# A change to a kernel

A Trainium2 kernel in raw Bass. Each change is traced through the code before it is run; then its result is given, and at the end why.

## The inputs

From the reference program:

~~~python
D_MODEL = 1024
BATCH = 1
SEQ = 1024
DEPTH = 1
N_MIXERS = 2
N_SB_LAYERS = (DEPTH + N_MIXERS - 1) // N_MIXERS
N_NSA_LAYERS = DEPTH // N_MIXERS
N_HEADS = 16
HEAD_DIM = 64
MIX_WIDTH = N_HEADS * HEAD_DIM
N_KV_HEADS = 4
GROUP = N_HEADS // N_KV_HEADS
SB_IN = 3 * MIX_WIDTH
NSA_IN = MIX_WIDTH + 6 * N_KV_HEADS * HEAD_DIM + 3 * N_HEADS
D_FF = ((8 * D_MODEL + 2) // 3 + 255) // 256 * 256
PLE_DIM = 256
Q_BLOCK = 128
REL_BUCKETS = 32
REL_MAX_DIST = 128
CMP_LEN = 32
CMP_STRIDE = 16
CMP_HIDDEN = 256
SEL_LEN = 64
SEL_TOPK = 16
WINDOW = 512
FORCED_SCORE = 100.0
EPS = 1e-6
_first_inputs = first_inputs
_narrow_inputs = first_inputs
EXPAND = 2
D_INNER = EXPAND * D_MODEL
D_CONV = D_INNER // 2
D_RET = D_INNER - D_CONV
RET_HEADS = 4
RET_QK_DIM = 256
RET_V_DIM = D_RET // RET_HEADS
CONV_WIDTH = 31
CHUNK = 128
ROPE_BASE = 10000.0
NORM_EPS = 1e-6
N_IN = 3 * D_CONV + 2 * RET_HEADS * RET_QK_DIM + 2 * D_RET
_first_inputs_2 = second_inputs
CHUNK_3 = 64
def setup_inputs(seed=0):
    out = dict(first_inputs(seed))
    for name, value in second_inputs(seed + 1).items():
        if name != "x":
            out[name + "_2"] = value
    for name, value in third_inputs(seed + 2).items():
        if name != "x":
            out[name + "_3"] = value
    return out
def setup_inputs(seed=0):
    import zlib
    import numpy as np
    out = dict(_drawn_inputs(seed))
    spreads = {}
    factors = {'conv_b_3': 2.71, 'ple_norm_w_3': 4.004}
    for name, (base, spread) in spreads.items():
        noise = np.random.default_rng([zlib.crc32(name.encode()), seed]).standard_normal(out[name].shape)
        drawn = base * np.exp(spread * noise) if base else spread * noise
        out[name] = __import__('jax').numpy.asarray(drawn.astype(out[name].dtype))
    for name, factor in factors.items():
        out[name] = (out[name] * factor).astype(out[name].dtype)
    return out
~~~

## The kernel

This version passes the check below. Parts that the changes do not touch are left out, as marked.

~~~python
from contextlib import ExitStack
import numpy as np
import concourse.bass as bass
from concourse import mybir
P = 128
D = 1024
KT = D // P
T = 1024
HALF = T // 2
F32 = mybir.dt.float32
F32R = mybir.dt.float32r
ACT = mybir.ActivationFunctionType
# ... lines 13 to 21 left out
RET_HEADS, RET_DIM = 4, 256
CHUNKS = T // P
# ... lines 24 to 61 left out
def pair_unit(m, th, paired=True):
# ... lines 63 to 97 left out
RET_ORDER = [("v", 0)] + [x for hd in range(RET_HEADS) for x in
                          [("qk", hd)] + ([("v", hd + 1)] if hd + 1 < RET_HEADS else []) + [("out", hd)]]
# ... lines 100 to 110 left out
RET_SPAN = 256
RET_SPANS = T // RET_SPAN
# ... lines 113 to 157 left out
MATS = ["ident", "after", "upto", "ones", "span_end"]
# ... lines 159 to 171 left out
def squares_added(name, k):
# ... lines 173 to 198 left out
def build(nc, ins, out, last=None):
# ... lines 200 to 203 left out
    ctx = ExitStack()
    with ctx:
        sems = {}
        def S(name):
            if name not in sems:
                sems[name] = ctx.enter_context(nc.semaphore(name))
            return sems[name]
        def sb(name, shape, dt=F32, stack=ctx):
            return stack.enter_context(nc.sbuf_tensor(name, shape, dt))
        def dram(name, shape):
            return nc.dram_tensor(name, shape, F32, kind="Internal").ap()
        banks = [ctx.enter_context(nc.psum_tensor(f"bank{b}", [P, 512], F32)) for b in range(2)]
        with ExitStack() as st:
# ... lines 217 to 220 left out
        mod = sb("mod", [P, 24])
        modg = sb("modg", [P, KT])
        eps = sb("eps", [P, 1])
        with ExitStack() as st:
            own_key = sb("own_key", [P, T], mybir.dt.bfloat16, st)
        dt = sb("dt", [P, CHUNKS, SSD_HEADS])
        da = sb("da", [P, CHUNKS, SSD_HEADS])
        msum = sb("msum", [P, 2 * P])
        with ExitStack() as st:
            rv = sb("rv", [P, 6, CHUNKS], F32, st)
            gs = sb("gs", [P, 2, 2, KT], F32, st)
            gg = sb("gg", [P, KT], F32, st)
# ... lines 233 to 238 stand in the diff
        h = sb("h", [P, KT, T])
        xh = sb("xh", [P, KT, T], F32R)
        xl = sb("xl", [P, KT, T], F32R)
        raw = sb("raw", [P, 2, KT, P])
        wh = sb("wh", [P, 2, KT, P], F32R)
        wl = sb("wl", [P, 2, KT, P], F32R)
        M = {name: mats[:, i, :] for i, name in enumerate(MATS)}
# ... lines 246 to 250 left out
        with ExitStack() as st:
# ... lines 252 to 255 left out
        with ExitStack() as st:
# ... lines 257 to 259 left out
            vtok = sb("vtok", [P, 2, CHUNKS, 2 * P], F32, st)
# ... lines 261 to 264 left out
        with ExitStack() as st:
# ... lines 266 to 270 left out
        with ExitStack() as st:
            pad_mod = sb("pad_mod", [P, 20 * T], F32, st)
            rawm = sb("rawm", [P, KT, 2 * P], F32, st)
        with ExitStack() as st:
# ... lines 275 to 281 left out
        with ExitStack() as st:
# ... lines 283 to 289 left out
        with ExitStack() as st:
            pad_8 = sb("pad_glu", [P, 4 * T], F32, st)
            sv = sb("sv", [P, 2, 2, T], F32, st)
        with ExitStack() as st:
            tabs = sb("tabs", [P, 4, T], F32, st)
            qr = sb("qr", [P, 2, T], F32, st)
            kr = sb("kr", [P, 2, T], F32, st)
            vt = sb("vt", [P, CHUNKS, 2 * P], F32, st)
            ot = sb("ot", [P, 2, T], F32, st)
# ... lines 299 to 304 left out
        with ExitStack() as st:
# ... lines 306 to 311 left out
        with ExitStack() as st:
# ... lines 313 to 325 left out
            dec = sb("dec", [P, 3, CHUNKS, SSD_HEADS], F32, st)
        s5 = h[:, :, :].rearrange("p k t -> p (k t)").rearrange("p (c q b) -> p c q b", c=2, q=S5_PAIRS)
        with ExitStack() as st:
# ... lines 329 to 343 left out
        with ExitStack() as st:
# ... lines 345 to 348 left out
        with ExitStack() as st:
# ... lines 350 to 384 left out
        def ret_unit(kind, hd):
            return units("ret") + RET_UNIT[kind, hd]
# ... lines 387 to 392 left out
        def evicted(eng, unit):
            eng.wait_ge(S(f"bank_free{unit.b % 2}"), unit.half(1))
# ... lines 395 to 513 left out
        def _(pe):
# ... lines 515 to 627 left out
            def norm_sum_wide(name, k):
                last_added = ADDED_TILES[name] - 1
                if k == last_added:
                    pe.wait_ge(S("norm_added"), squares_added(name, k))
# ... lines 632 to 636 left out
                    mm = nc.tensor.matmul(banks[NORM_BANK.get(name, 2) + th][:, :], M["ones"],
                                          x[:, th * HALF:(th + 1) * HALF], start=k == last_added, stop=k == KT - 1)
                    if th or k == KT - 1:
                        mm.then_inc(S("norm_summed"), 1)
            def norm_sum(name, k):
# ... lines 642 to 648 left out
                ones = M["ones"][:, 0:1]
                if k == last_added > 0:
                    pe.wait_ge(S("norm_added"), squares_added(name, k))
# ... lines 652 to 688 left out
                    mm = nc.tensor.matmul(banks[6][:, m:m + 1], msum[:, m * P:(m + 1) * P], M["ones"][:, 0:1],
                                          start=m == 0, stop=True, skip_group_check=True)
# ... lines 691 to 727 left out
            def scores(g, c):
# ... lines 729 to 732 left out
                for th in range(2):
                    evicted(pe, units("attn") + (last_unit - 1 + th))
                for a in range(2):
# ... lines 736 to 738 left out
                    rows = slice(a * HEAD_DIM, (a + 1) * HEAD_DIM)
# ... lines 740 to 742 left out
            def turn_weights(g, c):
                if c not in parts(g):
                    return
                for a in range(2):
# ... lines 747 to 750 left out
                    for q in range(part_width(g, c) // P):
                        s = c * HALF + q * P
                        mm = nc.tensor.transpose(banks[6 + n % 2][:, q * P:(q + 1) * P], ab[:, g % 2, a, s:s + P],
                                                 M["ident"])
                    mm.then_inc(S("at_full"), 1)
            def values(g):
# ... lines 757 to 759 left out
                if i == 0:
                    for u in range(4):
                        evicted(pe, a_unit(("v", j // 2, u)))
                pe.wait_ge(S("at_ready"), parts_before(g + 1))
                t = slice(i % 4 * P, (i % 4 + 1) * P)
                for s in range(i + 1):
                    keys = slice(0, P - 1 if s == i else P)
                    for a in range(2):
                        rows = slice(a * HEAD_DIM, (a + 1) * HEAD_DIM)
# ... lines 769 to 852 left out
                        tile_x(units("conv", i) + 2 * m, panels("conv", i) + m)
                pe.wait_ge(S("h_kept"), 2 * KT)
            def ret_v(hd, half):
                unit, panel = ret_unit("v", hd), ret_panel("v", hd)
                for u in (2 * half, 2 * half + 1):
                    v_unit(unit + u, panel, u)
# ... lines 859 to 866 stand in the diff
                def span(c):
                    return slice(c * RET_SPAN, (c + 1) * RET_SPAN)
                def scores(c):
                    if c == 2:
                        pe.wait_ge(S("rope_done"), n * 8 + 8)
                    o = banks[4 + c % 2]
                    for j in range(2):
                        for k in range(2):
                            mm = nc.tensor.matmul(o[:, 256 * j:256 * j + RET_SPAN - j * P],
                                                  kr[:, k, (2 * c + j) * P:(2 * c + j + 1) * P],
                                                  qr[:, k, c * RET_SPAN + j * P:(c + 1) * RET_SPAN],
                                                  start=k == 0, stop=k == 1, skip_group_check=True)
                    mm.then_inc(S("ret_scores"), 1)
                def turn_keys(c):
                    for j in range(2):
                        for k in range(2):
                            mm = nc.tensor.transpose(banks[3][:, (2 * j + k) * P:(2 * j + k + 1) * P],
                                                     kr[:, k, (2 * c + j) * P:(2 * c + j + 1) * P], M["ident"])
# ... lines 885 to 890 stand in the diff
                    for j in range(2):
                        for m in range(2):
                            mm = nc.tensor.matmul(o[:, m * RET_SPAN + j * P:(m + 1) * RET_SPAN],
                                                  vt[:, 2 * c + j, m * P:(m + 1) * P],
                                                  pt[:, c % 2, 256 * j:256 * j + RET_SPAN - j * P],
                                                  start=j == 0 and m == 0, stop=c == 0 and j == 1,
# ... lines 897 to 899 left out
                def earlier_values(c):
                    pe.wait_ge(S("keys_state_kept"), kept(c - 1, 2))
                    for m in range(2):
                        for k in range(2):
                            mm = nc.tensor.matmul(banks[6 + c % 2][:, m * RET_SPAN:(m + 1) * RET_SPAN],
                                                  ret_state[:, k * RET_DIM + m * P:k * RET_DIM + (m + 1) * P],
                                                  qr[:, k, span(c)], start=False, stop=k == 1, skip_group_check=True)
                    mm.then_inc(S("ret_values"), 1)
                def state(c):
                    pe.wait_ge(S("keys_state_kept"), kept(c, 1))
                    for j in range(2):
                        for k in range(2):
                            mm = nc.tensor.matmul(banks[2][:, k * RET_DIM:(k + 1) * RET_DIM],
                                                  ktok[:, (2 * j + k) * P:(2 * j + k + 1) * P], vt[:, 2 * c + j, :],
                                                  start=c == 0 and j == 0 and k == 0, stop=c == RET_SPANS - 2 and j == 1,
# ... lines 915 to 919 left out
                for c in range(RET_SPANS):
                    values(c)
                    if c:
                        earlier_values(c)
                    if c + 1 < RET_SPANS:
                        state(c)
# ... lines 926 to 937 stand in the diff
                    pe.wait_ge(S("mean_acc"), KT)
# ... lines 939 to 950 stand in the diff
                out_two(ret_unit("out", n), ret_panel("out", n), rh, rl,
                        "conv_ln" if n == RET_HEADS - 1 else None,
                        second=lambda: pe.wait_ge(S("rl_ready"), n * 2 + 2), sums_at=KT - 1)
            if "ret" in run:
                for half in range(2):
                    ret_v(0, half)
                for n in range(RET_HEADS):
                    retention(n)
            def hidden_and_out(name, high, low, sem, norm, in_high=xh, in_low=xl, split=None):
                for kind, i in TURN_ORDER:
# ... lines 961 to 967 left out
                    else:
                        pe.wait_ge(S(sem), i * 4 + 4)
                        s = slice(2 * (i % 2), 2 * (i % 2) + 2)
# ... lines 971 to 976 left out
            if "s5_u" in run:
# ... lines 978 to 988 left out
                for th in range(2):
                    bank_free(units("dt") + th)
                    t = slice(th * HALF, (th + 1) * HALF)
# ... lines 992 to 998 left out
                def dt_turn():
                    for th in range(2):
                        evicted(pe, units("dt") + th)
                    for c in range(CHUNKS):
                        mm = nc.tensor.transpose(banks[2][:, c * SSD_HEADS:(c + 1) * SSD_HEADS],
                                                 dt_rows[:, c * P:(c + 1) * P], M["ident"][0:SSD_HEADS, 0:SSD_HEADS])
                    mm.then_inc(S("dt_step"), 1)
                def dec_sum():
                    pe.wait_ge(S("da_ready"), 1)
                    for r, name in enumerate(("upto", "after", "ones")):
                        mm = nc.tensor.matmul(banks[3][:, r * P:(r + 1) * P], M[name],
# ... lines 1010 to 1023 left out
            def ssd_turn_x(c):
                pe.wait_ge(S(f"f_in{c % 2}"), (c // 2 + 1) * 16)
                for q in range(8):
                    mm = nc.tensor.transpose(banks[q // 4][:, q % 4 * P:(q % 4 + 1) * P], f[:, c % 2, q, :], M["ident"])
                mm.then_inc(S("x_turned"), 1)
            def ssd_turn_b(c):
                if c:
                    pe.wait_ge(S("state_ready"), c + 1)
                for q in range(SSD_GROUPS):
                    mm = nc.tensor.transpose(banks[6][:, q * P:(q + 1) * P], f[:, c % 2, 8 + q, :], M["ident"])
# ... lines 1034 to 1039 left out
            def ssd_decays(c):
                pe.wait_ge(S("mt_ready"), c + 1)
                for q in range(4):
# ... lines 1043 to 1046 left out
                    nc.tensor.matmul(banks[seg_banks[q]][:, :], M["after"],
# ... lines 1048 to 1057 left out
            def ssd_intra(c):
                pe.wait_ge(S("w_masked"), c + 1)
                for hd in range(SSD_HEADS):
                    mm = nc.tensor.matmul(banks[2 + hd // 8][:, hd % 8 * SSD_P:(hd % 8 + 1) * SSD_P], lt[:, hd, :],
                                          xd[:, hd * SSD_P:(hd + 1) * SSD_P], start=False, stop=True,
# ... lines 1063 to 1082 left out
            def ssd_turn_y(c):
                pe.wait_ge(S("ys_ready"), c + 1)
                for q in range(8):
                    mm = nc.tensor.transpose(banks[2 + q // 4][:, q % 4 * P:(q % 4 + 1) * P],
                                             ys[:, q * P:(q + 1) * P], M["ident"])
# ... lines 1088 to 1092 left out
                    mm = nc.tensor.matmul(banks[7][:, :], M["ones"],
                                          sq2[:, :].rearrange("p (g m t) -> p g m t", g=SSD_GROUPS, m=2)[:, :, m, :],
                                          start=m == 0, stop=m == 1)
# ... lines 1096 to 1104 left out
            if "ssd_out" in run:
# ... lines 1106 to 1128 left out
                pe.wait_ge(S("ssd_low"), CHUNKS // 2)
# ... lines 1130 to 1132 left out
                pe.wait_ge(S("ssd_low"), CHUNKS)
# ... lines 1134 to 1145 left out
        def _(act):
# ... lines 1147 to 1151 left out
            def side_high(n):
                act.wait_ge(S("side_in"), 16 * n)
                A(ph[:, :, :], pf[:, :, :], ACT.Copy).then_inc(S("ph_ready"), 1)
            def norm_square(name, k, src=h, tile=None):
                tile = k if tile is None else tile
                if k == 0 and name in ADDED_TILES:
                    act.wait_ge(S("norm_low"), SPLIT0[name])
                    A(acc[:, :], src[:, tile, :], ACT.Square).then_inc(S("norm_square"), 1)
                    return
                added = ADDED_TILES.get(name, 0)
                if k >= 2 and 1 <= k - 2 < added:
                    act.wait_ge(S("norm_added"), squares_added(name, k - 2))
                elif k >= 2:
                    act.wait_ge(S("norm_summed"), SUMMED0[name] + max(k - 1 - max(added - 1, 0), 0))
                A(nb["sq"][:, k % 2, :], src[:, tile, :], ACT.Square).then_inc(S("norm_square"), 1)
# ... lines 1167 to 1201 left out
            def attn_take(key):
# ... lines 1203 to 1212 left out
                else:
# ... lines 1214 to 1216 left out
                    A(vtok[:, i % 2, 2 * u:2 * u + 2, :], banks[u % 2][:, :].rearrange("p (c n) -> p c n", n=2 * P),
                      ACT.Copy).then_inc(S(f"bank_free{u % 2}"), 1)
# ... lines 1219 to 1245 left out
            def take_turned(g, c):
# ... lines 1247 to 1251 left out
                for a in range(2):
                    n = parts_before(g, c) + a
                    act.wait_ge(S("at_full"), n + 1)
                    A(at_[:, a, c * HALF:c * HALF + w], banks[6 + n % 2][:, :w], ACT.Copy).then_inc(S("at_ready"), 1)
# ... lines 1256 to 1268 left out
            for g in range(STEPS):
# ... lines 1270 to 1278 left out
                if g % 4 == 3:
# ... lines 1280 to 1283 left out
                    A(oh[:, j % 2, half * HALF:(half + 1) * HALF], banks[5][:, :], ACT.Copy
                      ).then_inc(S("oh_ready"), 1)
            if "ffn_first" in run:
                for k in range(KT):
                    for th in range(2):
                        evicted(act, a_unit(("half", 7, 2 * k + th)))
# ... lines 1290 to 1296 left out
                def hidden(unit, gh_before, parity, first=False):
                    for m in range(2):
# ... lines 1299 to 1302 left out
                        for th in range(2):
                            evicted(act, unit + (4 * m + pair_unit(1, th, paired)))
                            A(gh[:, parity, m, th * HALF:(th + 1) * HALF], gt[:, th, :], ACT.Copy
# ... lines 1306 to 1322 left out
            def side_take(name, norm):
                for m in range(2 * KT):
                    th = m % 2
                    produced(act, units(name) + m)
                    A(side[:, m // 2, th * HALF:(th + 1) * HALF], banks[th][:, :], ACT.Copy
# ... lines 1328 to 1346 left out
            if "side1" in run:
                for k in range(KT):
                    for th in range(2):
                        evicted(act, units("ffn_last") + (2 * k + th))
# ... lines 1351 to 1359 left out
            def conv_take(n, j, th):
# ... lines 1361 to 1364 left out
                A(sv[:, n % 2, j, th * HALF:(th + 1) * HALF], banks[u.b % 2][:, :], (ACT.Sigmoid, ACT.Copy)[j]
                  ).then_inc(S(f"bank_free{u.b % 2}"), 1)
            def convolution(n):
# ... lines 1368 to 1377 left out
                for m in range(2):
# ... lines 1379 to 1382 left out
                    for th in range(2):
                        evicted(act, unit + (4 + 2 * m + th))
                    act.dma_start(gate_spill[m, n], gates[:, m, :]).then_inc(S("gates_stored"), 16)
            if "conv" in run:
                norm_highs("first_final", "mod", {PAIR_TAKEN[j]: lambda j=j: conv_take(0, j, 0) for j in range(2)})
# ... lines 1388 to 1390 left out
            def ret_v(hd, half, unit=None):
                for u in (2 * half, 2 * half + 1) if unit is None else (2 * half + unit,):
                    produced(act, ret_unit("v", hd) + u)
                    A(vt[:, 2 * u:2 * u + 2, :], banks[u % 2][:, :].rearrange("p (c n) -> p c n", n=2 * P), ACT.Copy
# ... lines 1395 to 1398 left out
            def retention(n):
# ... lines 1400 to 1403 left out
                if n == RET_HEADS - 1:
                    conv_store(KT - 1)
                def kept(c, part):
                    return 2 * (n * (RET_SPANS - 1) + c) + part
                def keep_keys(c):
                    act.wait_ge(S("keys_and_state"), kept(c, 1))
                    A(ktok, banks[3][:, :], ACT.Copy).then_inc(S("keys_state_kept"), 1)
                def keep_state(c):
                    act.wait_ge(S("keys_and_state"), kept(c, 2))
                    A(ret_state, banks[2][:, :], ACT.Copy).then_inc(S("keys_state_kept"), 1)
# ... lines 1414 to 1421 stand in the diff
                        keep_keys(c + 1)
# ... lines 1423 to 1437 stand in the diff
                if n == 0:
                    act.wait_ge(S("conv_stored0"), KT // 2 * 16)
                    act.wait_ge(S("conv_stored1"), (KT // 2 - 1) * 16)
                if n == RET_HEADS - 1:
                    cv_load(CONV_LOADS[2])
                for th in range(2):
                    t = slice(th * HALF, (th + 1) * HALF)
                    for m in range(2):
                        act.wait_ge(S("ry_done"), n * 4 + (2 * th + m + 1))
                        A(rh[:, m, t], ot[:, m, t], ACT.Copy).then_inc(S("rh_ready"), 1)
                    if n + 1 < RET_HEADS:
                        ret_v(n + 1, 1, th)
                if n + 1 < RET_HEADS:
# ... lines 1451 to 1458 left out
            if "ret" in run:
# ... lines 1460 to 1462 left out
                for n in range(RET_HEADS):
                    retention(n)
            if "pw" in run:
# ... lines 1466 to 1469 left out
                def pw_high(i, u):
                    m, th = pair_tile(u, i == 0)
                    evicted(act, turn_unit("pw", "in", i) + u)
                    A(yh[:, 2 * (i % 2) + m, th * HALF:(th + 1) * HALF], yt[:, u % 2, :], ACT.Copy
# ... lines 1474 to 1479 left out
                for i in range(1, 4):
                    for u in (2, 3):
                        evicted(act, turn_unit("pw", "in", i - 1) + u)
# ... lines 1483 to 1488 left out
                for k in range(KT):
                    for th in range(2):
                        evicted(act, last + (2 * k + th))
# ... lines 1492 to 1502 left out
            def spill_tiles(name, first, func, permuted=False, paired=False):
                for i in turns(act, 4):
# ... lines 1505 to 1510 left out
                    for m in range(2):
# ... lines 1512 to 1517 left out
                        for th in range(2):
                            evicted(act, unit + pair_unit(m, th, together))
                        act.dma_start(spills[n * 2 + (first + m)], spill[:, m, :]).then_inc(S(f"spilled{m}"), 16)
            def ssd_steps(c, part):
# ... lines 1522 to 1524 left out
                for hd in range(8 * part, 8 * part + 8):
                    mm = A(mt[:, hd, :], M["upto"], ACT.Copy, scale=da[:, c, hd:hd + 1])
                if part:
                    mm.then_inc(S("mt_ready"), 1)
            if "s5_u" in run:
                norm_highs("second_final", taken={
                    PAIR_TAKEN[m]: lambda m=m: spill_tile(units("s5_u"), m, 0, m, ACT.Copy, True) for m in range(2)})
                spill_tiles("s5_u", 0, ACT.Copy, True, True)
                act.wait_ge(S("h_kept"), 4 * KT)
                act.dma_start(h_spill[:, :, :], h[:, :, :]).then_inc(S("h_moved"), 16)
                def s5_kernel(n):
# ... lines 1536 to 1538 left out
                    for par in range(2):
                        mm = A(gm[:, :, :].rearrange("p (q a) h -> p a q h", a=2)[:, par],
                               banks[6 + par][:, 0:4 * S5_H].rearrange("p (q h) -> p q h", h=S5_H), ACT.Copy)
# ... lines 1542 to 1550 left out
                    for c in range(2):
                        mm = A(w1[:, n % 2, c], banks[2 + c][:, :].rearrange("p (q n) -> p q n", n=P), ACT.Copy)
                    mm.then_inc(S("w1_ready"), 1)
                def s5_inputs(n):
# ... lines 1555 to 1557 left out
                    for c in range(2):
                        mm = A(s5[:, c, 4 * n:4 * n + 4, :], banks[4 + c][:, :].rearrange("p (q b) -> p q b", b=P),
                               ACT.Copy)
# ... lines 1561 to 1574 left out
                def first_tap(e):
                    if e == 0:
                        act.wait_ge(S("zeroed"), 3)
                    for th in range(2):
                        evicted(act, xbc_unit(e) + th)
# ... lines 1580 to 1582 left out
                def take_xbc(e):
                    if e >= 2:
                        act.wait_ge(S("xo_ready"), e - 1)
                    for th in range(2):
                        produced(act, xbc_unit(e) + th)
                        A(xc[:, e % 2, SSD_TAPS - 1 + th * HALF:SSD_TAPS - 1 + (th + 1) * HALF], banks[th][:, :],
                          ACT.Copy).then_inc(S(f"bank_free{th}"), 1)
# ... lines 1590 to 1664 left out
            def ssd_take_b(c):
# ... lines 1666 to 1668 left out
                A(bt[:, :], banks[6][:, :], ACT.Copy).then_inc(S("bt_ready"), 1)
            def ssd_square(c):
# ... lines 1671 to 1673 left out
                A(sq2[:, :], gz[:, :], ACT.Square).then_inc(S("ssd_square"), 1)
# ... lines 1675 to 1704 left out
            if "glu" in run:
                act.wait_ge(S("ssd_low"), CHUNKS)
# ... lines 1707 to 1713 left out
                for k in range(KT):
# ... lines 1715 to 1723 left out
                    A(y5h[:, k, :], yg[:, k % 2, :], ACT.Copy).then_inc(S("yg_high"), 1)
# ... lines 1725 to 1762 left out
        def _(dve):
            V = nc.vector
            steps_done = 0
            def link(ins):
                nonlocal steps_done
                steps_done += 1
                ins.then_inc(S("vector_step"), 1)
                dve.wait_ge(S("vector_step"), steps_done)
            def norm_add(name, k):
# ... lines 1772 to 1774 left out
                if k:
                    dve.wait_ge(S("norm_added"), squares_added(name, k - 1))
# ... lines 1777 to 1839 left out
            def add_tiles(unit, gates=None, half_way=None, norm=None, then=None):
                for n in range(KT):
                    if n == KT // 2 and half_way is not None:
                        half_way()
                    for th in range(2):
                        t = slice(th * HALF, (th + 1) * HALF)
                        produced(dve, unit + (2 * n + th))
                        if gates is None:
                            V.tensor_tensor(h[:, n, t], banks[th][:, :], h[:, n, t], ALU.add
                                            ).then_inc(S(f"bank_free{th}"), 1)
                        else:
                            V.scalar_tensor_tensor(h[:, n, t], banks[th][:, :], gates(n), h[:, n, t],
                                                   ALU.mult, ALU.add).then_inc(S(f"bank_free{th}"), 1)
                    if norm is not None and n:
                        norm_add(norm, n - 1)
                    if then is not None:
                        then(n)
# ... lines 1857 to 1960 left out
            if "ffn_first" in run:
# ... lines 1962 to 1986 left out
                def mod_products(n):
                    dve.wait_ge(S("mod_in"), n * 16 + 16)
                    for k in range(KT):
# ... lines 1990 to 1992 left out
                        else:
                            dve.wait_ge(S("mod_step"), n * 9 + k)
                            mm = V.scalar_tensor_tensor(msum[:, :], rawm[:, k, :], c_, msum[:, :], ALU.mult, ALU.add)
                        mm.then_inc(S("mod_step"), 1)
                def mod_add(n):
                    dve.wait_ge(S("mod_done"), n + 1)
                    c = COLS["ada_b_2"][0]
                    if isinstance(n, int):
                        m_, b_ = mod[:, 2 * n:2 * n + 2], cols[:, c + 2 * n:c + 2 * n + 2]
                    else:
                        m_, b_ = mod[:, bass.ds(n * 2, 2)], cols[:, bass.ds(n * 2 + c, 2)]
                    V.tensor_tensor(m_, banks[6][:, 0:2], b_, ALU.add).then_inc(S("mod_step"), 1)
# ... lines 2005 to 2009 left out
                with dve.Fori(0, TURNS["ffn"]) as i:
# ... lines 2011 to 2014 left out
                    add_tiles(unit + 8)
# ... lines 2016 to 2019 left out
                    add_tiles(unit + 32, then=lambda n: hidden_low(i * 8 + 8, 0, 1, [n // 2 - 1]) if n in (2, 4) else None)
                add_tiles(units("ffn_last"), norm="ple")
            def gate_add(name, g, norm):
                for m in range(2 * KT):
                    t = slice(m % 2 * HALF, (m % 2 + 1) * HALF)
                    evicted(dve, units(name) + m)
# ... lines 2026 to 2028 left out
                    V.tensor_tensor(h[:, m // 2, t], h[:, m // 2, t], sg[:, m % 2, :], ALU.add
# ... lines 2030 to 2040 left out
            if "conv" in run:
                dve.wait_ge(S("mod_step"), 9 * MOD_BATCHES)
                V.scalar_tensor_tensor(modg[:, :], mod[:, 8:16], 1.0, col("norm_g_2", 0, 8), ALU.add, ALU.mult
# ... lines 2044 to 2048 left out
                norm_split("first_final", lambda k: gg[:, k:k + 1], "mod")
# ... lines 2050 to 2053 left out
            def conv_input(n):
# ... lines 2055 to 2057 left out
                for th in range(2):
                    for j in range(2):
                        evicted(dve, unit + pair_unit(j, th, n == 0))
                    o, t = CONV_TAPS - 1 + th * HALF, slice(th * HALF, (th + 1) * HALF)
# ... lines 2062 to 2065 left out
            def conv_tap(n, k, acc, out):
                for th in range(2):
                    t = slice(th * HALF, (th + 1) * HALF)
                    o, a_in = acc(th), apad[:, n % 2, k + th * HALF:k + (th + 1) * HALF]
                    w = col("conv_w_2", n * CONV_TAPS + k)
                    if k == 0:
# ... lines 2072 to 2074 left out
                        V.tensor_scalar(o, a_in, w, col("conv_b_2", n), ALU.mult, ALU.add).then_inc(S("conv_step"), 1)
                        continue
                    dve.wait_ge(S("conv_step"), n * CONV_STEPS + (2 * k - 1 + th))
                    if k < CONV_TAPS - 1:
                        V.scalar_tensor_tensor(o, a_in, w, o, ALU.mult, ALU.add).then_inc(S("conv_step"), 1)
                    else:
                        if 2 <= n < KT - 1:
                            dve.wait_ge(S(f"conv_stored{n % 2}"), n // 2 * 16)
                        V.scalar_tensor_tensor(out(th), a_in, w, o, ALU.mult, ALU.add).then_inc(S("conv_done"), 1)
# ... lines 2084 to 2091 left out
            def conv_added(n, tile):
# ... lines 2093 to 2095 left out
                if n == 1:
                    V.tensor_tensor(conv_sum[:, :], cout[:, 0, :], tile, ALU.add).then_inc(S("mean_acc"), 2)
                    return
                dve.wait_ge(S("mean_acc"), n)
                V.tensor_tensor(conv_sum[:, :], conv_sum[:, :], tile, ALU.add).then_inc(S("mean_acc"), 1)
# ... lines 2101 to 2108 left out
            def ln_center(k):
                tile = LN_TILES[k]
                dve.wait_ge(S(f"pair_in{tile // 2}"), 32)
                for th in range(2):
                    dve.wait_ge(S("mean_sum"), th + 1)
                    c_ = cv[:, tile, th * HALF:(th + 1) * HALF]
                    V.scalar_tensor_tensor(c_, banks[MEAN_BANK + th][:, :], -1.0 / D, c_, ALU.mult, ALU.add
                                           ).then_inc(S("ln_centered"), 1)
            def ln_step(n):
                if LN_FIRST + n < KT:
                    ln_center(LN_FIRST + n)
                if n == 0:
# ... lines 2121 to 2126 stand in the diff
                    u0 = ret_unit("qk", n) + 4 * x
                    cos, sin = tabs[:, 2 * x, :], tabs[:, 2 * x + 1, :]
                    for th in range(2):
                        t = slice(th * HALF, (th + 1) * HALF)
                        produced(dve, u0 + th)
                        V.tensor_tensor(dst[:, 0, t], cos[:, t], banks[th][:, :], ALU.mult)
                        V.tensor_tensor(dst[:, 1, t], sin[:, t], banks[th][:, :], ALU.mult
                                        ).then_inc(S(f"bank_free{th}"), 1)
                    last_taps(2)
                    for th in range(2):
                        t = slice(th * HALF, (th + 1) * HALF)
# ... lines 2138 to 2141 left out
                            dve.wait_ge(S("gates_stored"), 2 * KT * 16)
                        V.tensor_tensor(rt[:, 0, :], sin[:, t], banks[th][:, :], ALU.mult)
                        V.tensor_tensor(rt[:, 1, :], cos[:, t], banks[th][:, :], ALU.mult
                                        ).then_inc(S(f"bank_free{th}"), 1)
                        evicted(dve, u0 + (2 + th))
                        V.tensor_tensor(dst[:, 0, t], dst[:, 0, t], rt[:, 0, :], ALU.subtract
# ... lines 2148 to 2153 stand in the diff
                    dve.wait_ge(S("ret_scores"), n * RET_SPANS + c + 1)
                    if c >= 2:
                        dve.wait_ge(S("ret_values"), n * RET_SPANS + c - 1)
                    V.tensor_tensor(pt[:, c % 2, 0:3 * P], banks[4 + c % 2][:, 0:3 * P], span_mask, ALU.mult
# ... lines 2158 to 2170 stand in the diff
                dve.wait_ge(S("rg_in"), n * 16 + 16)
                for th in range(2):
                    dve.wait_ge(S("r_spread"), n * 4 + 2 * th + 2)
                    t = slice(th * HALF, (th + 1) * HALF)
                    for m in range(2):
                        V.scalar_tensor_tensor(ot[:, m, t], ot[:, m, t], col("ret_gn_g_2", 2 * n + m), banks[2 + th][:, :],
                                               ALU.mult, ALU.mult).then_inc(S("r_scaled"), 1)
                    for m in range(2):
                        dve.wait_ge(S("r_scaled"), n * 4 + (2 * th + m + 1))
                        V.scalar_tensor_tensor(ot[:, m, t], ot[:, m, t], col("ret_gn_b_2", 2 * n + m), rg[:, m, t],
                                               ALU.add, ALU.mult).then_inc(S("ry_done"), 1)
                for th in range(2):
                    t = slice(th * HALF, (th + 1) * HALF)
                    for m in range(2):
# ... lines 2185 to 2191 stand in the diff
            if "pw" in run:
                dve.wait_ge(S("ln_centered"), 2 * KT)
                def pw_gate(i, u):
                    m, th = pair_tile(u, i == 0)
                    unit = turn_unit("pw", "in", i) + u
                    dve.wait_ge(S("cg_in"), i * 16 + 16)
                    produced(dve, unit)
# ... lines 2199 to 2202 left out
                def pw_low(i, u):
                    m, th = pair_tile(u, i == 0)
                    t, y = slice(th * HALF, (th + 1) * HALF), 2 * (i % 2) + m
# ... lines 2206 to 2213 left out
                for kind, i in TURN_ORDER:
                    if kind == "out":
                        add_tiles(turn_unit("pw", "out", i), lambda n: mod[:, 16 + n:17 + n],
                                  norm="second_final" if i == 3 else None,
                                  then=lambda n: pw_last_low(i + 1) if n == 0 and i < 3 else None)
# ... lines 2219 to 2232 left out
            if "s5_u" in run:
# ... lines 2234 to 2241 left out
                def powers(n, first):
                    r = []
                    for c in range(2):
                        q = s5p[:, c, first:first + S5_TAU, 4 * n:4 * n + 4]
                        q = q if first else q[:, ::-1]
                        r.append(q.rearrange("p a q -> p q a").unsqueeze(3).broadcast_to([P, 4, S5_TAU, S5_H]))
                    return r
                def over_tau(t):
                    return [x.unsqueeze(2).broadcast_to([P, 4, S5_TAU, S5_H]) for x in t]
                def s5_kernel(n):
                    if n:
                        dve.wait_ge(S("gm_done"), n)
                    q = [s5c[:, c, 4 * n:4 * n + 4].unsqueeze(2).broadcast_to([P, 4, S5_H]) for c in range(2)]
# ... lines 2255 to 2258 left out
                def s5_local(n):
                    dve.wait_ge(S("s5_local"), n + 1)
                    for q in range(8):
                        d_ = col("s5_D_3", 8 * n + q)
                        mm = V.scalar_tensor_tensor(u5[:, 8 * n + q, :], u5[:, 8 * n + q, :], d_,
                                                    banks[6 + q // 4][:, q % 4 * P:(q % 4 + 1) * P], ALU.mult, ALU.add)
# ... lines 2265 to 2272 left out
                def s5_add(n):
                    dve.wait_ge(S("s5_carried"), n + 1)
                    for par in range(2):
                        y = u5[:, 8 * n + par:8 * n + 8:2, 1:]
                        mm = TT(y, y, banks[4 + par][:, :].rearrange("p (g b) -> p g b", b=P)[:, :, 1:], ALU.add)
# ... lines 2278 to 2280 left out
                def advance(new, old, a, shape, last=False):
# ... lines 2282 to 2286 left out
                    link(TT(new, new, t1, ALU.add))
                    link(TT(new[:, 0], new[:, 0], t2[:, 1], ALU.subtract))
                    mm = TT(new[:, 1], new[:, 1], t2[:, 0], ALU.add)
# ... lines 2290 to 2293 left out
                def within_run(j):
                    shape = [P, 2, S5_PAIRS, S5_RUNS]
                    a = [powers_a[:, c, :, 0:1].unsqueeze(1).broadcast_to(shape) for c in range(2)]
                    advance(runs[:, :, :, :, j], runs[:, :, :, :, j - 1], a, shape)
                def next_run(g):
                    shape = [P, 2, S5_PAIRS, S5_RUN]
                    a = [powers_a[:, c].unsqueeze(1).broadcast_to(shape) for c in range(2)]
                    advance(runs[:, :, :, g, :], runs[:, :, :, g - 1, S5_RUN - 1:S5_RUN].broadcast_to(shape), a, shape,
# ... lines 2302 to 2304 left out
                while m < S5_RUN:
                    last_ = [s5q[:, c, :, m - 1:m].broadcast_to([P, S5_PAIRS, m]) for c in range(2)]
# ... lines 2307 to 2312 left out
                def xbc_taps(e):
                    m = e % 2
                    dve.wait_ge(S("x_first"), e + 1)
                    for k in range(1, SSD_TAPS):
# ... lines 2317 to 2320 left out
                        V.scalar_tensor_tensor(o, a_in, w, o, ALU.mult, ALU.add).then_inc(
                            S("x_step" if k < SSD_TAPS - 1 else "xo_ready"), 1)
                def step_widths():
                    dve.wait_ge(S("dt_step"), 6)
                    V.scalar_tensor_tensor(dt[:, :, :], dt[:, :, :], 0.0, dtmp[:, :, :], ALU.max, ALU.add
                                           ).then_inc(S("dt_step"), 1)
                    dve.wait_ge(S("dt_step"), 7)
                    V.scalar_tensor_tensor(da[:, :, :], dt[:, :, :], -1.0,
                                           expA[:, :].unsqueeze(1).broadcast_to([P, CHUNKS, SSD_HEADS]), ALU.mult,
# ... lines 2330 to 2463 left out
            if "glu" in run:
                dve.wait_ge(S("h_moved"), 32)
                for k in range(KT):
                    for u in (2 * k, 2 * k + 1):
# ... lines 2468 to 2470 left out
                        TT(h[:, m, t], banks[u % 2][:, :], h[:, m, t], ALU.add).then_inc(S(f"bank_free{u % 2}"), 1)
# ... lines 2472 to 2480 left out
                for kind, i in TURN_ORDER:
                    unit = turn_unit("glu", kind, i)
                    if kind == "out":
                        add_tiles(unit, half_way=(lambda: side_low(2)) if i == 3 else None,
                                  norm="ple3" if i == 3 else None,
                                  then=lambda n: glu_low(i + 1, 1) if n == 0 and i < 3 else None)
# ... lines 2487 to 2546 left out
    for kind, hd in RET_ORDER:
# ... lines 2548 to 2603 left out
    for hd in range(RET_HEADS):
# ... lines 2605 to 2624 left out
~~~

## The check

Each version is built for the chip and then run in the instruction-level simulator with its race detector on. The run must end, and the outputs must be finite and agree with the reference within bounds. A version can fail by a data race, a semaphore race, a deadlock, NaN or inf, wrong values, a read of memory that it has not written, or a refusal by the build. The simulator fills memory that was never written with NaN and refuses most reads of bytes that still belong to an earlier tile.

## Change 1, to the kernel above

~~~diff
--- before.py
+++ after.py
@@ -233,6 +233,8 @@
         dtmp = sb("dtmp", [P, CHUNKS, SSD_HEADS])
         expA = sb("expA", [P, SSD_HEADS])
         cf = sb("cf", [P, KT, 2])
+        with ExitStack() as st:
+            vm = sb("vm", [P, CHUNKS], F32, st)
         s5c = sb("s5c", [P, 12, S5_PAIRS])
         s5p = sb("s5p", [P, 2, S5_TAU + 1, S5_PAIRS])
         sb("pad_small", [P, 8])
@@ -859,8 +861,6 @@
             def retention(n):
                 for m in range(4):
                     tile_x(ret_unit("qk", n) + 2 * m, ret_panel("qk", n) + m)
-                evicted(pe, ret_unit("v", n) + 2)
-                evicted(pe, ret_unit("v", n) + 3)
                 pe.wait_ge(S("rope_done"), n * 8 + 6)
                 def kept(c, part):
                     return 2 * (n * (RET_SPANS - 1) + c) + part
@@ -885,6 +885,7 @@
                     mm.then_inc(S("keys_and_state"), 1)
                 def values(c):
                     pe.wait_ge(S("p_masked"), n * RET_SPANS + c + 1)
+                    pe.wait_ge(S("v_centered"), n * RET_SPANS + c + 1)
                     if c >= 2:
                         pe.wait_ge(S("o_ready"), n * RET_SPANS + c - 1)
                     o = banks[6 + c % 2]
@@ -926,12 +927,6 @@
                     if c + 2 < RET_SPANS:
                         turn_keys(c + 1)
                         scores(c + 2)
-                pe.wait_ge(S("o_ready"), n * 4 + 4)
-                for th in range(2):
-                    for m in range(2):
-                        mm = nc.tensor.matmul(banks[2 + th][:, :], M["ones"], ot[:, m, th * HALF:(th + 1) * HALF],
-                                              start=m == 0, stop=m == 1)
-                    mm.then_inc(S("ret_sum"), 1)
                 if n + 1 < RET_HEADS:
                     ret_v(n + 1, 0)
                 else:
@@ -939,12 +934,10 @@
                     for th in range(2):
                         nc.tensor.matmul(banks[MEAN_BANK + th][:, :], M["ones"], conv_sum[:, th * HALF:(th + 1) * HALF],
                                          start=True, stop=True).then_inc(S("mean_sum"), 1)
-                pe.wait_ge(S("o_square"), n * 2 + 2)
                 for th in range(2):
-                    for m in range(2):
-                        mm = nc.tensor.matmul(banks[2 + th][:, :], M["ones"], qr[:, m, th * HALF:(th + 1) * HALF],
-                                              start=m == 0, stop=m == 1)
-                    mm.then_inc(S("ret_sum"), 1)
+                    pe.wait_ge(S("squares_added"), n * 2 + th + 1)
+                    nc.tensor.matmul(banks[2 + th][:, :], M["ones"], qr[:, 0, th * HALF:(th + 1) * HALF],
+                                     start=True, stop=True).then_inc(S("ret_sum"), 1)
                 if n + 1 < RET_HEADS:
                     ret_v(n + 1, 1)
                 pe.wait_ge(S("rl_ready"), n * 2 + 1)
@@ -1414,8 +1407,9 @@
                 keep_keys(0)
                 for c in range(RET_SPANS):
                     act.wait_ge(S("ret_values"), n * RET_SPANS + c + 1)
-                    A(ot[:, :, c * RET_SPAN:(c + 1) * RET_SPAN],
-                      banks[6 + c % 2][:, :].rearrange("p (m t) -> p m t", m=2), ACT.Copy).then_inc(S("o_ready"), 1)
+                    t, o = slice(c * RET_SPAN, (c + 1) * RET_SPAN), banks[6 + c % 2][:, :].rearrange("p (m t) -> p m t", m=2)
+                    A(ot[:, :, t], o, ACT.Copy)
+                    A(qr[:, :, t], o, ACT.Square).then_inc(S("o_ready"), 1)
                     if c + 1 < RET_SPANS:
                         keep_state(c)
                     if c + 2 < RET_SPANS:
@@ -1423,15 +1417,12 @@
                 if n == RET_HEADS - 1:
                     for k in CONV_LOADS[:2]:
                         cv_load(k)
-                act.wait_ge(S("o_centered"), n * 4 + 4)
-                for m in range(2):
-                    A(qr[:, m, :], ot[:, m, :], ACT.Square).then_inc(S("o_square"), 1)
                 if n + 1 < RET_HEADS:
                     ret_v(n + 1, 0)
                 load_functions(EXP_AND_LN)
                 for th in range(2):
                     b = banks[2 + th][:, :]
-                    act.wait_ge(S("ret_sum"), n * 4 + th + 3)
+                    act.wait_ge(S("ret_sum"), n * 2 + th + 1)
                     A(b, b, ACT.Ln, bias=eps[:, 0:1], scale=1.0 / RET_DIM).then_inc(S("r_spread"), 1)
                     act.wait_ge(S("r_spread"), n * 4 + 2 * th + 1)
                     A(b, b, ACT.Exp, scale=-0.5).then_inc(S("r_spread"), 1)
@@ -2121,6 +2112,12 @@
                     norm_add("conv_ln", 0)
                 if n + 1 < KT:
                     norm_add("conv_ln", n + 1)
+            def center_values(hd, u):
+                evicted(dve, ret_unit("v", hd) + u)
+                v, mean = vt[:, 2 * u:2 * u + 2, :], vm[:, 2 * u:2 * u + 2]
+                link(V.tensor_reduce(mean, v, mybir.AxisListType.X, ALU.add))
+                V.scalar_tensor_tensor(v, mean.unsqueeze(2).broadcast_to([P, 2, RET_DIM]), -1.0 / RET_DIM, v, ALU.mult,
+                                       ALU.add).then_inc(S("v_centered"), 1)
             def retention(n):
                 dve.wait_ge(S("tabs_in"), n * 16 + 16)
                 for x, dst in enumerate((qr, kr)):
@@ -2148,6 +2145,9 @@
                                         ).then_inc(S("rope_done"), 1)
                         V.tensor_tensor(dst[:, 1, t], dst[:, 1, t], rt[:, 1, :], ALU.add
                                         ).then_inc(S("rope_done"), 1)
+                    if n == 0:
+                        for u in (2 * x, 2 * x + 1):
+                            center_values(0, u)
                     if x == 0:
                         last_taps(2)
                 for c in range(RET_SPANS):
@@ -2158,13 +2158,10 @@
                                     ).then_inc(S("p_masked"), 1)
                     if c + 1 < RET_SPANS:
                         last_taps(TAPS_IN_SPAN)
-                dve.wait_ge(S("o_ready"), n * 4 + 4)
                 for th in range(2):
-                    dve.wait_ge(S("ret_sum"), n * 4 + (th + 1))
-                    for m in range(2):
-                        o = ot[:, m, th * HALF:(th + 1) * HALF]
-                        V.scalar_tensor_tensor(o, banks[2 + th][:, :], -1.0 / RET_DIM, o, ALU.mult, ALU.add
-                                               ).then_inc(S("o_centered"), 1)
+                    t = slice(th * HALF, (th + 1) * HALF)
+                    dve.wait_ge(S("o_ready"), n * RET_SPANS + 2 * th + 2)
+                    V.tensor_tensor(qr[:, 0, t], qr[:, 0, t], qr[:, 1, t], ALU.add).then_inc(S("squares_added"), 1)
                 if n == RET_HEADS - 1:
                     for k in range(LN_FIRST):
                         ln_center(k)
@@ -2185,7 +2182,9 @@
                         dve.wait_ge(S("rh_ready"), n * 4 + (2 * th + m + 1))
                         mm = V.tensor_tensor(rl[:, m, t], ot[:, m, t], rh[:, m, t].bitcast(F32), ALU.subtract)
                     mm.then_inc(S("rl_ready"), 1)
-                add_tiles(ret_unit("out", n), lambda n: mod[:, 16 + n:17 + n], then=ln_step if n == RET_HEADS - 1 else None)
+                add_tiles(ret_unit("out", n), lambda n: mod[:, 16 + n:17 + n],
+                          then=ln_step if n == RET_HEADS - 1 else
+                          lambda k: center_values(n + 1, k // 2) if k % 2 else None)
             if "ret" in run:
                 for n in range(RET_HEADS):
                     retention(n)
~~~

### Trace

1. Hunks in order.
- Allocation: `vm` [P, 8] F32 (32 bytes a partition), in a stack that closes before `s5c`.
- PE `retention`: two `evicted` waits on v units 2 and 3 removed.
- PE `values(c)`: new wait on `v_centered`.
- PE: the `o_ready` wait and the `ot` sums into banks 2, 3 removed.
- PE: the `o_square` wait is replaced by `squares_added`; one matmul per `th` over `qr[:, 0]`.
- ACT: bank 6+c%2 is copied to `ot` and squared to `qr`; `o_ready` moves to the square.
- ACT: `o_centered` wait and squares removed; the `ret_sum` wait becomes `n * 2 + th + 1`.
- DVE: `center_values` added, with `vm`, `vt`, `link`, `v_centered`; called in the n=0 rope and in `add_tiles` for n<3.
- DVE: centering of `ot` replaced by an in-place add of squares.

2. Is the algebra the same? `vt[:, chunk, :]` holds tokens on partitions and 256 value dimensions along the row. Each output is a linear combination of v rows, through `values`, or through `state` then `earlier_values`. If every v row has mean zero, every output has mean zero over its 256 dimensions. The centering is `-mean_sum/256 + v`, so `ot` arrives centered. The squares of m=0 and m=1 are added, and the ones matmul adds 128 partitions, giving all 256 dimensions. `scale=1.0 / RET_DIM` still fits. Values agree.

3. Operands of `center_values`. `tensor_reduce` takes [P,2,256] to [P,2] along the free axis, in F32. The second instruction reads a [P,2] mean broadcast with step 0, and `v`, and writes `v` in place; all SBUF, from partition 0. The Trainium skill warns that a DVE statistic read by the next DVE instruction can be stale without a wait. `link` increments `vector_step` and waits for it, which closes this read. `vm` is written before each read.

4. Who writes `vt` before DVE reads it? ACT copies unit u to `vt[:, 2u:2u+2]` with a `bank_free` increment. `evicted(dve, ret_unit("v", hd) + u)` waits for it. Unit u is chunks 2u and 2u+1, and `values(c)` reads chunks 2c, 2c+1, so the unit index equals the span.

5. Counts of `v_centered`. Head 0: x=0 centers u=0,1 and x=1 centers u=2,3, reaching 4. During out(0), k=1,3,5,7 center u=0..3 of head 1, reaching 8. PE `values(0)` of n=1 waits for 5, and `values(3)` for 8. Head 3 is centered in out(2), reaching 16; its last wait is 16. `state(c)` reads the same chunks after `values(c)`. The removed `evicted` waits are covered, since each centering waited for its copy.

6. Can ACT overwrite `vt` for head n+1 while PE still reads head n? ACT calls `ret_v(n + 1, 0)` after waiting `ret_values` n*4+4. `state(2)` and the last `values(3)` precede that increment in PE order, and the Trainium skill states that matmuls complete in program order. The DVE write of head n finished before PE used it. Closed.

7. Does the square overwrite live `qr`? For c=0, ACT waits for `ret_values` n*4+1 and writes columns 0:256. `scores(0)` read only columns 0:256, and its mask preceded `values(0)`. For c=2, `earlier_values(2)` is the last reader of columns 512:768 and raises the awaited count. `scores(3)` reads 768:1024, untouched until c=3. No live column is overwritten.

8. Does `o_ready` on the second ACT instruction cover both? ACT is strict FIFO by the Trainium skill, and both read the same bank, so a square's completion follows the copy. DVE reads `ot` only after still later ACT work, through `r_spread`. `values(2)` waits for n*4+1, so bank 6 is reused after both reads; `values(3)` waits n*4+2 for bank 7.

9. Squares. DVE th=0 waits for n*4+2 (spans 0, 1), th=1 for n*4+4 (spans 2, 3), matching halves of 512 columns. `squares_added` goes up by 2 a head; PE waits n*2+1 and n*2+2. `ret_sum` now rises by 2 a head, and ACT waits n*2+th+1: 1, 2, then 7, 8 at n=3. Bank 2 was last read by `keep_state(2)`, awaited in `earlier_values(3)`; bank 3 by `keep_keys(2)`, awaited in `state(2)`. Other users of the retired `o_centered` and `o_square` would be in left-out lines.

10. The removed PE wait `o_ready` n*4+4. For n<3 the next write of banks 6, 7 is `values` of the next head; PE has by then waited `squares_added` n*2+2, which implies `o_ready` n*4+4. For n=3 the next writes are the mean matmuls into `banks[MEAN_BANK + th]`, before `squares_added`. Are these banks 6, 7? If so, bank 6 is safe, because `keep_state(2)` follows span 2's reads on ACT and PE awaited it; bank 7 would be rewritten while ACT reads span 3. If they are 4, 5, the `p_masked` waits for c=2 and c=3 already order the reads. `MEAN_BANK` is left out, so this stays open.

11. `qr` reuse by the next head: rope writes follow `produced` on units that PE issues after the sums, so the PE reads are over. `vm` reuse: the next reduce on the same columns comes a head later, and the `vector_step` waits that `link` makes in the centerings between cover the earlier read and write.

12. Deadlock? After its span loop PE issues v(n+1) units 0, 1, and ACT takes them without waiting for DVE centering. DVE adds squares once ACT has finished the spans. PE sums, then issues v units 2, 3 before `rl_ready`. ACT takes one after each `rh` half. DVE then reaches out(n) and the centering, whose copies depend on nothing in out(n). At n=0 all v units precede qk in `RET_ORDER`. No cycle.

13. `vm` lies on the first 32 bytes of `s5c`. If `s5c` were filled before retention, centering would destroy it. The printed uses of `s5c` are in the later `s5_u` phase; the lines that fill it are left out. Peak space does not grow, as `s5c` has 12 rows of pairs over the same bytes.

14. Weighing. The printed counts, the value alignment and the reuse of `qr` all close. Two unseen items remain: `MEAN_BANK` (a race on bank 7 if it is 6) and the time at which `s5c` is filled (a race or wrong values). No printed line makes either a fault. The riskiest new access is the square into `qr`; `act.wait_ge(S("ret_values"), n * RET_SPANS + c + 1)` closes it. The forecast is a pass, with a data race as the main alternative.

Verdict before the run: it passes the check (chance of passing: 66 in 100).

### Result

The version read memory that it had not written, or went out of bounds.

~~~text
RuntimeError: Attempt to read data for sbuf tensor s5c (id: 22) accessed memory that's potentially conflicting with
  - vm (line 212, 
~~~

## Trying a fix

Step 13 named this overlap. The message, cut after "line 212", refuses a read of `s5c` (id 22) over `vm` bytes; likely `s5c` was filled earlier. `vm` needs 32 bytes of its own; the unbound `pad_small` [P, 8] supplies exactly that without moving any allocation.

~~~diff
--- before.py
+++ after.py
@@ -234,9 +234,7 @@
         expA = sb("expA", [P, SSD_HEADS])
         cf = sb("cf", [P, KT, 2])
-        with ExitStack() as st:
-            vm = sb("vm", [P, CHUNKS], F32, st)
         s5c = sb("s5c", [P, 12, S5_PAIRS])
         s5p = sb("s5p", [P, 2, S5_TAU + 1, S5_PAIRS])
-        sb("pad_small", [P, 8])
+        vm = sb("vm", [P, CHUNKS])
         h = sb("h", [P, KT, T])
         xh = sb("xh", [P, KT, T], F32R)
~~~

`vm` no longer shares bytes with `s5c`, and both 32-byte shapes match, so every later address and the space total stay as they were. An earlier left-out tile could reach the padding, but `vm` is written before each read and nothing printed reads those bytes later. The open `MEAN_BANK` question of step 10 remains the main risk of a hidden second fault; a pass is more likely. Chance of passing: 83 in 100.

The patched version passed the check.

The pass confirms that `vm` in the bytes of `pad_small` clashes with no read that the check makes; the patched version was not run on a chip. It cures the fault, adds no wait and keeps all of the change. It gives up 32 bytes of padding in each partition. `vm` could also be one more plain `sb` allocation, for 32 more bytes. The early fill of `s5c` was a guess at left-out lines.

## Why change 1 failed

The simulator refuses most reads of bytes that still belong to an earlier tile, as the check's text states; the message names `vm` as that tile and `s5c` as the tile that was read. Before the change no printed line wrote scratch data over `s5c` during retention. On a chip nothing refuses the read: if the constants were filled earlier, it would compute with row sums in place of the first `s5c` columns, without any error.

The trace in hindsight. The forecast was wrong. Step 13 found the exact bytes: "`vm` lies on the first 32 bytes of `s5c`", and named the outcome if `s5c` were filled before retention. It then left the case open, and step 14 weighed it as no fault, naming "a race or wrong values" rather than the checker's refusal of bytes of another tile. Step 14 was also wrong to call the square into `qr` the riskiest new access; the riskiest was the write of `vm`.

What it did not weigh is the printed layout. `s5c` is allocated with `sb` on the outer stack, among `mod`, `dt`, `da` and `s5p`, which stay allocated for the whole kernel, while many buffers of one phase are placed under `st`. `s5_kernel` reads `s5c[:, c, 4 * n:4 * n + 4]` with no writer printed beside it. A permanent allocation that is consumed late may have been filled early (`dt` and `da` show that it need not be), so sharing it needed proof, and none was printed.

Step 10's doubt over `MEAN_BANK` did not show up: the patched version keeps those lines and passes.

To carry over. When a change puts a new scratch tile in a stack that closes before later allocations, list the tiles that take its bytes. Show that neither side writes shared bytes while the other still has a value there to be read, and that waits or an explicit drain keep the two uses apart. An overlap for which this is not shown is a leading suspect.
